# Transfer time of indirect DMAs in the offline scheduler's cost model, and which PE warm-up filler matmuls are emitted

A Trainium2 kernel in Tile, reviewed for correctness before it was run.

## The reference

~~~python
import jax
import jax.numpy as jnp
from jax import lax
import numpy as np
D_MODEL = 1024
BATCH = 1
SEQ = 1024
DEPTH = 2
D_MIX = D_MODEL
GROUP_WIDTH = D_MIX // 4
MLA_V_DIM = 64
MLA_HEADS = GROUP_WIDTH // MLA_V_DIM
MLA_NOPE_DIM = 64
MLA_ROPE_DIM = 32
MLA_QK_DIM = MLA_NOPE_DIM + MLA_ROPE_DIM
MLA_Q_LORA = 3 * D_MODEL // 16
MLA_KV_LORA = D_MODEL // 8
ROPE_THETA = 10000.0
ATTN_BLOCK = 128
POOL_WINDOWS = (2, 4, 8, 16)
POOL_GROUP = GROUP_WIDTH // len(POOL_WINDOWS)
HGRN_DK = 64
HGRN_DV = 64
HGRN_HEADS = GROUP_WIDTH // HGRN_DV
HGRN_CHUNK = 128
CONV_CH = GROUP_WIDTH
CONV_K = 31
N_EXPERT_GROUPS = 4
EXPERTS_PER_GROUP = 8
N_EXPERTS = N_EXPERT_GROUPS * EXPERTS_PER_GROUP
TOP_K = 2
D_EXPERT = D_MODEL // 2
MOE_BLOCK = 128
EPS = 1e-6
IN_SIZES = (MLA_Q_LORA, MLA_KV_LORA, MLA_ROPE_DIM, GROUP_WIDTH,
            HGRN_HEADS * HGRN_DK, HGRN_HEADS * HGRN_DK, HGRN_HEADS * HGRN_DV, HGRN_HEADS * HGRN_DV,
            2 * CONV_CH)
IN_COLS = sum(IN_SIZES)
IN_OFFSETS = tuple(int(v) for v in np.cumsum(IN_SIZES)[:-1])
kernel_name = 'hybrid_parallel_heads_hmoe'
def rms_norm(x, g):
    xf = x.astype(jnp.float32)
    y = xf * lax.rsqrt(jnp.mean(xf * xf, axis=-1, keepdims=True) + EPS)
    return (y * g.astype(jnp.float32)).astype(x.dtype)
def layer_norm(x, g, b):
    xf = x.astype(jnp.float32)
    mu = jnp.mean(xf, axis=-1, keepdims=True)
    var = jnp.mean(jnp.square(xf - mu), axis=-1, keepdims=True)
    y = (xf - mu) * lax.rsqrt(var + EPS)
    return (y * g.astype(jnp.float32) + b.astype(jnp.float32)).astype(x.dtype)
def rope_tables(positions):
    half = MLA_ROPE_DIM // 2
    inv_freq = ROPE_THETA ** (-jnp.arange(half, dtype=jnp.float32) / half)
    ang = positions.astype(jnp.float32)[..., None] * inv_freq
    return jnp.cos(ang)[:, :, None, :], jnp.sin(ang)[:, :, None, :]
def apply_rope(x, cos, sin):
    x1, x2 = jnp.split(x, 2, axis=-1)
    cos = cos.astype(x.dtype)
    sin = sin.astype(x.dtype)
    return jnp.concatenate([x1 * cos - x2 * sin, x1 * sin + x2 * cos], axis=-1)
def causal_attention(q, k, v):
    B, S, H, Dq = q.shape
    nb = S // ATTN_BLOCK
    qb = q.reshape(B, nb, ATTN_BLOCK, H, Dq).transpose(1, 0, 2, 3, 4)
    starts = jnp.arange(nb, dtype=jnp.int32) * ATTN_BLOCK
    kpos = jnp.arange(S, dtype=jnp.int32)
    scale = MLA_QK_DIM ** -0.5
    def block(args):
        qi, st = args
        s = jnp.einsum('bqhd,bkhd->bhqk', qi, k).astype(jnp.float32) * scale
        qpos = st + jnp.arange(ATTN_BLOCK, dtype=jnp.int32)
        s = jnp.where(kpos[None, :] <= qpos[:, None], s, -1e30)
        p = jax.nn.softmax(s, axis=-1).astype(v.dtype)
        return jnp.einsum('bhqk,bkhd->bqhd', p, v)
    o = lax.map(block, (qb, starts))
    return o.transpose(1, 0, 2, 3, 4).reshape(B, S, H, v.shape[-1])
def mla_mixer(cq, ckv, krope, cos, sin, q_a_g, w_uq, kv_a_g, w_ukv, q_g, k_g):
    B, S, _ = cq.shape
    q = (rms_norm(cq, q_a_g) @ w_uq).reshape(B, S, MLA_HEADS, MLA_QK_DIM)
    kv = (rms_norm(ckv, kv_a_g) @ w_ukv).reshape(B, S, MLA_HEADS, MLA_NOPE_DIM + MLA_V_DIM)
    k_nope, v = jnp.split(kv, [MLA_NOPE_DIM], axis=-1)
    k_rope = jnp.broadcast_to(krope[:, :, None, :], (B, S, MLA_HEADS, MLA_ROPE_DIM))
    k = jnp.concatenate([k_nope, k_rope], axis=-1)
    q = rms_norm(q, q_g)
    k = rms_norm(k, k_g)
    q = jnp.concatenate([q[..., :MLA_NOPE_DIM], apply_rope(q[..., MLA_NOPE_DIM:], cos, sin)], axis=-1)
    k = jnp.concatenate([k[..., :MLA_NOPE_DIM], apply_rope(k[..., MLA_NOPE_DIM:], cos, sin)], axis=-1)
    o = causal_attention(q, k, v)
    return o.reshape(B, S, MLA_HEADS * MLA_V_DIM)
def pool_mixer(u, w_pool, scale):
    B, S, _ = u.shape
    uf = u.astype(jnp.float32).reshape(B, S, len(POOL_WINDOWS), POOL_GROUP)
    cs = jnp.cumsum(uf, axis=1)
    t1 = jnp.arange(1, S + 1, dtype=jnp.float32)
    outs = []
    for gi, w in enumerate(POOL_WINDOWS):
        csg = cs[:, :, gi]
        lag = jnp.pad(csg, ((0, 0), (w, 0), (0, 0)))[:, :S]
        mean = (csg - lag) / jnp.minimum(t1, w)[None, :, None]
        outs.append(mean - uf[:, :, gi])
    pooled = jnp.stack(outs, axis=2).astype(u.dtype)
    y = jnp.einsum('bsgc,gcd->bsgd', pooled, w_pool)
    return y.reshape(B, S, GROUP_WIDTH) * scale
def gated_recurrence_chunked(q, k, v, logf):
    B, S, H, DK = q.shape
    DV = v.shape[-1]
    nc = S // HGRN_CHUNK
    def to_chunks(a):
        return a.reshape(B, nc, HGRN_CHUNK, H, a.shape[-1]).transpose(1, 0, 3, 2, 4)
    causal = jnp.tril(jnp.ones((HGRN_CHUNK, HGRN_CHUNK), dtype=bool))
    def step(state, inp):
        qc, kc, vc, lc = inp
        b = jnp.cumsum(lc, axis=2)
        o_inter = jnp.einsum('bhtd,bhdv->bhtv', qc * jnp.exp(b), state)
        diff = b[:, :, :, None, :] - b[:, :, None, :, :]
        decay = jnp.exp(jnp.where(causal[:, :, None], diff, -jnp.inf))
        a = jnp.einsum('bhtd,bhtsd,bhsd->bhts', qc, decay, kc)
        o_intra = jnp.einsum('bhts,bhsv->bhtv', a, vc)
        b_last = b[:, :, -1:, :]
        new_state = jnp.exp(b_last[:, :, 0, :])[..., None] * state + \
            jnp.einsum('bhsd,bhsv->bhdv', kc * jnp.exp(b_last - b), vc)
        return new_state, o_inter + o_intra
    state0 = jnp.zeros((B, H, DK, DV), jnp.float32)
    _, o = lax.scan(step, state0, (to_chunks(q), to_chunks(k), to_chunks(v), to_chunks(logf)))
    return o.transpose(1, 0, 3, 2, 4).reshape(B, S, H, DV)
def hgrn2_mixer(hq, hf, hi, hg, lb, out_g):
    B, S, _ = hq.shape
    q = jax.nn.silu(hq.astype(jnp.float32)).reshape(B, S, HGRN_HEADS, HGRN_DK)
    zf = hf.astype(jnp.float32).reshape(B, S, HGRN_HEADS, HGRN_DK)
    lbh = lb.reshape(HGRN_HEADS, HGRN_DK)
    logf = jnp.logaddexp(jnp.log(lbh), jnp.log1p(-lbh) + jax.nn.log_sigmoid(zf))
    k = -jnp.expm1(logf)
    v = hi.astype(jnp.float32).reshape(B, S, HGRN_HEADS, HGRN_DV)
    o = gated_recurrence_chunked(q, k, v, logf)
    g = hg.astype(jnp.float32).reshape(B, S, HGRN_HEADS, HGRN_DV)
    o = rms_norm(o, out_g) * jax.nn.silu(g)
    return o.reshape(B, S, GROUP_WIDTH).astype(hq.dtype)
def conformer_conv_mixer(u2, dw_w, dw_b, ln_g, ln_b):
    a, gate = jnp.split(u2, 2, axis=-1)
    u = a * jax.nn.sigmoid(gate)
    u = lax.conv_general_dilated(
        u, dw_w[:, None, :].astype(u.dtype), window_strides=(1,), padding=[(CONV_K - 1, 0)],
        dimension_numbers=('NWC', 'WIO', 'NWC'), feature_group_count=CONV_CH) + dw_b
    u = layer_norm(u, ln_g, ln_b)
    return jax.nn.silu(u)
def token_mixer(h, cos, sin, lb, w_in, q_a_g, w_uq, kv_a_g, w_ukv, q_g, k_g, w_pool, pool_scale,
                hgrn_out_g, dw_w, dw_b, ln_g, ln_b, w_out):
    z = h @ w_in
    cq, ckv, krope, u_pool, hq, hf, hi, hg, u_conv = jnp.split(z, list(IN_OFFSETS), axis=-1)
    y_mla = mla_mixer(cq, ckv, krope, cos, sin, q_a_g, w_uq, kv_a_g, w_ukv, q_g, k_g)
    y_pool = pool_mixer(u_pool, w_pool, pool_scale)
    y_hgrn = hgrn2_mixer(hq, hf, hi, hg, lb, hgrn_out_g)
    y_conv = conformer_conv_mixer(u_conv, dw_w, dw_b, ln_g, ln_b)
    y = jnp.concatenate([y_mla, y_pool, y_hgrn, y_conv], axis=-1)
    return y @ w_out
def hierarchical_moe(h, rg_w, rg_b, re_w, re_b, w1, w3, w2):
    B, S, D = h.shape
    N = B * S
    xf = h.reshape(N, D)
    g_logits = (xf @ rg_w).astype(jnp.float32) + rg_b
    g_prob = jax.nn.softmax(g_logits, axis=-1)
    g_idx = jnp.argmax(g_logits, axis=-1).astype(jnp.int32)
    g_w = jnp.take_along_axis(g_prob, g_idx[:, None], axis=-1)
    e_logits = ((xf @ re_w).astype(jnp.float32) + re_b).reshape(N, N_EXPERT_GROUPS, EXPERTS_PER_GROUP)
    e_logits = jnp.take_along_axis(e_logits, g_idx[:, None, None], axis=1)[:, 0]
    top_l, top_i = lax.top_k(e_logits, TOP_K)
    e_w = jax.nn.softmax(top_l, axis=-1) * g_w
    expert_id = (g_idx[:, None] * EXPERTS_PER_GROUP + top_i).reshape(-1).astype(jnp.int32)
    weight = e_w.reshape(-1)
    token = jnp.repeat(jnp.arange(N, dtype=jnp.int32), TOP_K)
    A = N * TOP_K
    order = jnp.argsort(expert_id)
    e_sorted = expert_id[order]
    tok_sorted = token[order]
    w_sorted = weight[order]
    counts = jax.ops.segment_sum(jnp.ones((A,), jnp.int32), expert_id, num_segments=N_EXPERTS)
    start = jnp.cumsum(counts) - counts
    padded = (counts + MOE_BLOCK - 1) // MOE_BLOCK * MOE_BLOCK
    padded_end = jnp.cumsum(padded)
    padded_start = padded_end - padded
    dest = padded_start[e_sorted] + jnp.arange(A, dtype=jnp.int32) - start[e_sorted]
    n_rows = (-(-A // MOE_BLOCK) + N_EXPERTS) * MOE_BLOCK
    n_blocks = n_rows // MOE_BLOCK
    row_tok = jnp.full((n_rows,), N, jnp.int32).at[dest].set(tok_sorted)
    row_w = jnp.zeros((n_rows,), jnp.float32).at[dest].set(w_sorted)
    blk_start = jnp.arange(n_blocks, dtype=jnp.int32) * MOE_BLOCK
    blk_expert = jnp.minimum(jnp.searchsorted(padded_end, blk_start, side='right'), N_EXPERTS - 1)
    x_pad = jnp.concatenate([xf, jnp.zeros((1, D), xf.dtype)], axis=0)
    def run_block(args):
        toks, wts, e = args
        xb = x_pad[toks]
        hb = jax.nn.silu(xb @ w1[e]) * (xb @ w3[e])
        return (hb @ w2[e]) * wts[:, None].astype(xb.dtype)
    yb = lax.map(run_block, (row_tok.reshape(n_blocks, MOE_BLOCK), row_w.reshape(n_blocks, MOE_BLOCK), blk_expert))
    y = jnp.zeros((N + 1, D), h.dtype).at[row_tok].add(yb.reshape(n_rows, D).astype(h.dtype))
    return y[:N].reshape(B, S, D)
def setup_inputs(seed: int = 0) -> dict:
    key = jax.random.key(seed)
    ks = jax.random.split(key, 32)
    f32 = jnp.float32
    L, D = DEPTH, D_MODEL
    def nrm(k, shape, scale):
        return jax.random.normal(k, shape, f32) * scale
    def gain(k, shape):
        return 1.0 + 0.02 * jax.random.normal(k, shape, f32)
    return {
        'x': nrm(ks[0], (BATCH, SEQ, D), 1.0),
        'c': nrm(ks[1], (BATCH, D), 1.0),
        'positions': jnp.arange(SEQ, dtype=jnp.int32)[None, :] + jax.random.randint(ks[2], (BATCH, 1), 0, 4096, dtype=jnp.int32),
        'w_ada': nrm(ks[3], (L, D, 6 * D), 0.5 * D ** -0.5),
        'b_ada': nrm(ks[4], (L, 6 * D), 0.02),
        'norm1_g': gain(ks[5], (L, D)),
        'norm2_g': gain(ks[6], (L, D)),
        'w_in': nrm(ks[7], (L, D, IN_COLS), D ** -0.5),
        'q_a_norm_g': gain(ks[8], (L, MLA_Q_LORA)),
        'w_uq': nrm(ks[9], (L, MLA_Q_LORA, MLA_HEADS * MLA_QK_DIM), MLA_Q_LORA ** -0.5),
        'kv_a_norm_g': gain(ks[10], (L, MLA_KV_LORA)),
        'w_ukv': nrm(ks[11], (L, MLA_KV_LORA, MLA_HEADS * (MLA_NOPE_DIM + MLA_V_DIM)), MLA_KV_LORA ** -0.5),
        'q_norm_g': gain(ks[12], (L, MLA_QK_DIM)),
        'k_norm_g': gain(ks[13], (L, MLA_QK_DIM)),
        'w_pool': nrm(ks[14], (L, len(POOL_WINDOWS), POOL_GROUP, POOL_GROUP), POOL_GROUP ** -0.5),
        'pool_scale': 1.0 + 0.1 * jax.random.normal(ks[15], (L, GROUP_WIDTH), f32),
        'hgrn_lb_logits': nrm(ks[16], (DEPTH, HGRN_HEADS * HGRN_DK), 1.0),
        'hgrn_out_norm_g': gain(ks[17], (L, HGRN_DV)),
        'conv_dw_w': nrm(ks[18], (L, CONV_K, CONV_CH), CONV_K ** -0.5),
        'conv_dw_b': nrm(ks[19], (L, CONV_CH), 0.02),
        'conv_ln_g': gain(ks[20], (L, CONV_CH)),
        'conv_ln_b': nrm(ks[21], (L, CONV_CH), 0.02),
        'w_out': nrm(ks[22], (L, D_MIX, D), D_MIX ** -0.5),
        'router_group_w': nrm(ks[23], (L, D, N_EXPERT_GROUPS), D ** -0.5),
        'router_group_b': nrm(ks[24], (L, N_EXPERT_GROUPS), 0.01),
        'router_expert_w': nrm(ks[25], (L, D, N_EXPERTS), D ** -0.5),
        'router_expert_b': nrm(ks[26], (L, N_EXPERTS), 0.01),
        'w1': nrm(ks[27], (L, N_EXPERTS, D, D_EXPERT), D ** -0.5),
        'w3': nrm(ks[28], (L, N_EXPERTS, D, D_EXPERT), D ** -0.5),
        'w2': nrm(ks[29], (L, N_EXPERTS, D_EXPERT, D), D_EXPERT ** -0.5),
    }
def reference(x, c, positions, w_ada, b_ada, norm1_g, norm2_g, w_in, q_a_norm_g, w_uq, kv_a_norm_g, w_ukv,
              q_norm_g, k_norm_g, w_pool, pool_scale, hgrn_lb_logits, hgrn_out_norm_g, conv_dw_w, conv_dw_b,
              conv_ln_g, conv_ln_b, w_out, router_group_w, router_group_b, router_expert_w, router_expert_b,
              w1, w3, w2):
    cos, sin = rope_tables(positions)
    lb_cum = jnp.cumsum(jax.nn.softmax(hgrn_lb_logits.astype(jnp.float32), axis=0), axis=0)
    lower_bounds = lb_cum - lb_cum[0:1]
    c_act = jax.nn.silu(c)
    for l in range(DEPTH):
        mod = (c_act @ w_ada[l] + b_ada[l])[:, None, :]
        sh1, sc1, g1, sh2, sc2, g2 = jnp.split(mod, 6, axis=-1)
        h = rms_norm(x, norm1_g[l]) * (1 + sc1) + sh1
        x = x + g1 * token_mixer(h, cos, sin, lower_bounds[l], w_in[l], q_a_norm_g[l], w_uq[l], kv_a_norm_g[l],
                                 w_ukv[l], q_norm_g[l], k_norm_g[l], w_pool[l], pool_scale[l], hgrn_out_norm_g[l],
                                 conv_dw_w[l], conv_dw_b[l], conv_ln_g[l], conv_ln_b[l], w_out[l])
        h = rms_norm(x, norm2_g[l]) * (1 + sc2) + sh2
        x = x + g2 * hierarchical_moe(h, router_group_w[l], router_group_b[l], router_expert_w[l],
                                      router_expert_b[l], w1[l], w3[l], w2[l])
    return x
_drawn_inputs = setup_inputs
def setup_inputs(seed=0):
    import zlib
    import numpy as np
    out = dict(_drawn_inputs(seed))
    spreads = {}
    factors = {'norm1_g': 5.495,
     'norm2_g': 3.164,
     'q_a_norm_g': 8.0,
     'kv_a_norm_g': 8.0,
     'q_norm_g': 8.0,
     'k_norm_g': 8.0,
     'hgrn_lb_logits': 3.436,
     'hgrn_out_norm_g': 8.0,
     'conv_dw_b': 6.476,
     'conv_ln_g': 27.343,
     'conv_ln_b': 25.124,
     'router_group_b': 8.0,
     'router_expert_b': 6.909}
    for name, (base, spread) in spreads.items():
        noise = np.random.default_rng([zlib.crc32(name.encode()), seed]).standard_normal(out[name].shape)
        drawn = base * np.exp(spread * noise) if base else spread * noise
        out[name] = jnp.asarray(drawn.astype(out[name].dtype))
    for name, factor in factors.items():
        out[name] = (out[name] * factor).astype(out[name].dtype)
    return out
~~~

## The kernel before

This version passed the check below.

Parts that the change does not touch are left out, as marked.

~~~python
import bisect
import collections
import contextlib
import functools
import heapq
import math
import random
from collections import deque
from contextlib import ExitStack
import numpy as np
import concourse.bass as bass
import concourse.tile as tile
from concourse import bass_utils, mybir
from concourse.masks import make_identity
from concourse.tensor_handle import PSumTensorHandle, SBTensorHandle
from concourse._compat import with_exitstack
F32 = mybir.dt.float32
F32R = mybir.dt.float32r
BF16 = mybir.dt.bfloat16
I32 = mybir.dt.int32
U32 = mybir.dt.uint32
U8 = mybir.dt.uint8
AF = mybir.ActivationFunctionType
ALU = mybir.AluOpType
AX = mybir.AxisListType
PSUM = bass.MemoryType.PSUM
DRAM = bass.MemoryType.DRAM
P = 128
S = 1024
D = 1024
L = 2
NT = S // P
KT = D // P
NE = 32
FE = 512
EPS = 1e-6
NEG = -1e30
HALF = 512
TPH = HALF // P
LEVELS = (128, 64, 32, 16, 8, 4, 2)
BIG = float(1 << 20)
MAXOVER = 16
NSLOT = 39
NRING = 7
NHP = 2
NMM = 5
LANES = 4
QK_SPARE = 4
WO_SPARE = 4
RES0 = 14
RES = 10
SPLIT_AHEAD = 3
H2 = "ACT"
NFIRST = 2
NWFIRST = 1
NAHEAD = 4
ADA = {
    0: ((80.0, None, tuple((0, g, True) for g in (2, 3, 4))), (0.0, ("qk", 0), ((0, 5, False), *((1, g, True) for g in range(6))))),
    1: ((80.0, None, ()), (0.0, ("qk", 0), ())),
}
IDLE = 0.5
LAG = ({}, {})
QK_GATE = (("conv", 1), ("yhgrn", 1))
IN_ORD = ("hq conv hv mla pool", "conv hq hv mla pool")
AHEAD = 3500.0
ROUNDS = 6
REBINDS = 20
SEEDS = (0, 0, 0)
NOISE = 500.0
SLOTS = {"slot": tuple(f"s{n}" for n in range(30)), "long": tuple(f"l{n}" for n in range(16)), "bank": tuple(f"b{n}" for n in range(7))}
LOOP = True
TABLES = {AF.Exp: "exp", AF.Ln: "ln", AF.Silu: "silu", AF.Sigmoid: "sigmoid", AF.Sin: "sin"}
ENGINES = ("PE", "Activation", "DVE", "Pool", "SP")
LATENCY = {
    "Activation": {"DVE": 140, "PE": 285, "Pool": 170, "Activation": 35, "SP": 160},
    "DVE": {"Activation": 128, "PE": 220, "Pool": 155, "DVE": 127, "SP": 155},
    "PE": {"Activation": 197, "DVE": 196, "Pool": 224, "PE": 0, "SP": 222},
    "Pool": {"Activation": 75, "DVE": 60, "PE": 136, "Pool": 102, "SP": 120},
}
TABLE_LOAD = 1283.0
TABLE_SLACK = 1300.0
DMA_RATE = 360.0
DMA_ISSUE = {"SP": 475.0, "Pool": 1038.0}
DMA_START = {"SP": 1100.0, "Pool": 2140.0}
DMA_DONE = 960.0
PE_TICK = 10240.0 / 3
PE_BUSY = 3340
PE_WARM = 4400
WARM_LEAD = 400.0
FILL = 216.0
PE_FORCE = 3700
FILL_RATE = 2.37
NEXT = mybir.DependencyInfo(mybir.DependencyClass.NoSync, mybir.DependencyReason.DATA)
AFTER = mybir.DependencyInfo(mybir.DependencyClass.Sync, mybir.DependencyReason.SCHED_ONLY)
class Op:
    def __init__(self, engine, method, args, kw):
        self.engine, self.method, self.args, self.kw = engine, method, args, kw
        self.outs, self.ins = [], []
        first = "out" not in kw
        for a in args:
            if isinstance(a, bass.AP):
                (self.outs if first else self.ins).append(a)
                first = False
        for n, a in kw.items():
            if isinstance(a, bass.IndirectOffsetOnAxis):
                self.ins.append(a.ap)
            elif isinstance(a, bass.AP):
                (self.outs if n in ("out", "accum_out") else self.ins).append(a)
        self.dma = "dma" in method
        self.in_order = False
        self.operands = [(a, False) for a in self.ins] + [(a, True) for a in self.outs]
@functools.lru_cache(maxsize=None)
def bits(offset, size, pattern):
    m = (1 << size) - 1
    for step, count in sorted(pattern):
        if count > 1 and step:
            step *= size
            one, m = m, 0
            block, n = one, 1
            while n * 2 <= count:
                block |= block << (step * n)
                n *= 2
            m = block
            for n in range(n, count):
                m |= one << (step * n)
    return m << (offset * size)
SIZE = {F32: 4, F32R: 4, I32: 4, U32: 4, BF16: 2, U8: 1}
def region(ap):
    pat = ap.ap
    if str(ap.space) == bass.MemoryType.DRAM:
        return 0, 1, (ap.offset, ap.offset + 1 + sum(abs(s) * (c - 1) for s, c in pat))
    step, count = pat[0]
    p, off = divmod(ap.offset, step) if step and step > 1 else (0, ap.offset)
    return p, p + count, bits(off, SIZE[ap.dtype], tuple(map(tuple, pat[1:])))
def meets(a, b):
    if a[0] >= b[1] or b[0] >= a[1]:
        return False
    if isinstance(a[2], tuple):
        return a[2][0] < b[2][1] and b[2][0] < a[2][1]
    return a[2] & b[2] != 0
def dependences(I, turn_of):
    seen, holder, last_turn, before, out, pe = {}, {}, {}, {}, [], {}
    for n, op in enumerate(I):
        D = set()
        R = [(ap.tensor.name, region(ap), w) for ap, w in op.operands if not ap.tensor.name.startswith("in_")]
        for name, r, w in R:
            psum = name.startswith("ps_")
            if name not in seen:
                seen[name] = []
                slot = turn_of.get(name)
                if slot is not None:
                    if slot in holder:
                        before[name] = [a[1] for a in seen[holder[slot]]]
                    holder[slot] = name
                    if slot[:2] in last_turn:
                        before.setdefault(name, []).append(last_turn[slot[:2]])
                    last_turn[slot[:2]] = n
                    D.update(before.get(name, ()))
            hits = [i for q, i, v in seen[name] if (w or v or psum) and (psum or meets(r, q))]
            D.update(hits or before.get(name, ()))
        for name, r, w in R:
            l = seen[name]
            if w and name.startswith("ps_"):
# ... lines 164 to 177 left out
def duration(op):
    e = op.engine
    out, src, method = op.outs[0], op.ins, op.method
    N = max(a.free_size() for a in (*src, out))
    if e == "Activation":
        more = len(op.outs) - 1 + sum(s.free_size() == 1 for s in src[1:])
        return 0.833 * N + (51.5 if str(src[0].space) == bass.MemoryType.PSUM else 94) + 93 * more
    if e == "DVE":
        if method == "memset":
            return (0.52 if out.dtype == BF16 else 1.042) * N + 8
        if method == "reciprocal":
            return 6.1 * N + 69
        scalar = method in ("tensor_scalar", "scalar_tensor_tensor", "tensor_tensor_scan")
        wide = [s for s in src if s.free_size() >= max(2, N // 2)]
        fast = not any(str(s.space) == bass.MemoryType.PSUM for s in (*wide, out)) and len(wide) < 2 and (method == "tensor_copy" or scalar)
        if method == "tensor_copy" and wide and str(wide[0].space) != bass.MemoryType.PSUM:
            fast = True
        return (0.52 if fast else 1.042) * N + 68 + (62 * (len(src) - len(wide)) if scalar and N > 1 else 0)
    if op.kw.get("op") == ALU.pow:
        return 165 * N + 300
    if method == "memset":
        return 0.83 * N + 40
    if method == "iota":
        return 1.8 * N + 40
    if method == "tensor_copy":
        return 3.6 * N + 60
    return 2.1 * N + 145
def pe_duration(op):
    w, mv = op.ins
    N, M, K = op.outs[0].free_size(), w.free_size(), w.ap[0][1]
    one, load = N / 2.4, M / 2.4
    passes = 1 if mv.dtype != F32 else 2 if op.method == "transpose" else 4
    if mv.dtype == F32R:
        load *= 2
    elif mv.dtype == BF16:
        load /= 4
    t = max(25.0, one + (passes - 1) * max(one, load)) + 2.7 * passes
    if mv.dtype == F32R:
        t += 15
    elif passes == 4:
        t = max(t, 4 * load + 11)
    return t, load, one, K / P * M / P * N * passes
def shares_port(op):
    if op.dma or op.engine not in ("DVE", "Pool"):
        return False
    chip = [a for a in op.ins if str(a.space) != bass.MemoryType.PSUM and a.free_size() > 1]
    if op.engine == "Pool":
        return bool(chip)
    if len(chip) > 1:
        return True
    near = all(str(a.space) != bass.MemoryType.PSUM for a in (*op.ins, *op.outs))
    return near and bool(chip) and op.method in ("tensor_copy", "tensor_scalar")
class Schedule:
    def __init__(self, I, turn_of, in_order, shared):
        n = self.n = len(I)
        self.I = I
        self.D = dependences(I, turn_of)
        self.E = [op.engine for op in I]
        self.dma = [op.dma for op in I]
        self.uses = {}
        for k, op in enumerate(I):
            for name in dict.fromkeys(ap.tensor.name for ap, _ in op.operands):
                if name in shared:
                    self.uses.setdefault(name, []).append(k)
        for name, l in self.uses.items():
            s = set(l)
            followed = {i for k in l for i in self.D[k]}
            self.uses[name] = (l, [k for k in l if not s.intersection(self.D[k])], [k for k in l if k not in followed])
        self.chain = set()
        last = {}
        for k, op in enumerate(I):
            if self.dma[k]:
                if not op.in_order:
                    continue
                q = "load"
            elif in_order[k]:
                q = self.E[k]
            else:
                continue
            if q in last:
                if last[q] not in self.D[k]:
                    self.D[k].append(last[q])
                self.chain.add((last[q], k))
            last[q] = k
        self.dur, self.transfer, self.pe = [0.0] * n, [0.0] * n, {}
        for k, op in enumerate(I):
            e = self.E[k]
            if self.dma[k]:
                sizes = [ap.nbytes() for ap, _ in op.operands if str(ap.space) != bass.MemoryType.DRAM and ap.dtype != I32]
                self.transfer[k] = min(sizes or [ap.nbytes() for ap, _ in op.operands]) / DMA_RATE
                self.dur[k] = DMA_ISSUE[e]
            elif e == "PE":
                self.pe[k] = pe_duration(op)
                self.dur[k] = self.pe[k][0]
            else:
                self.dur[k] = duration(op)
        self.port = [shares_port(op) for op in I]
        self.table = [TABLES.get(op.args[2]) if op.method == "activation" else None for op in I]
        self.share(())
    def delay(self, i, k):
        return DMA_DONE if self.dma[i] else LATENCY[self.E[i]].get(self.E[k], 150.0)
    def share(self, slots):
        before, after = [[] for _ in range(self.n)], [[] for _ in range(self.n)]
        self.before, self.after = before, after
        have = [set(l) for l in self.D]
        edges = [(i, k) for k in range(self.n) for i in self.D[k]]
        for l in slots:
            for a, b in zip(l, l[1:]):
                for k in self.uses[b][1]:
                    for i in self.uses[a][2]:
                        if i != k and i not in have[k]:
                            have[k].add(i)
                            edges.append((i, k))
        for i, k in edges:
            chained = (i, k) in self.chain
            t = 0.0 if chained and self.dma[i] else self.delay(i, k)
            before[k].append((i, t, chained))
            after[i].append((k, t, chained))
    def bind(self, got, slots, kinds_of, resident, kept):
        start, span = got[2], got[4]
        times = []
        for name, (l, _, _) in self.uses.items():
            a = min(start[k] for k in l)
            b = max(span[k][1] + DMA_DONE if span[k] else start[k] + self.dur[k] + 200 for k in l)
            times.append((-1.0 if name in resident else a, name, math.inf if name in kept else b))
        end = {name: b for _, name, b in times}
        for name in resident:
            end.setdefault(name, math.inf if name in kept else 0.0)
        taken = set(resident.values())
        free = {kind: [(0.0, s) for s in l if s not in taken] for kind, l in slots.items()}
        kind_of = {s: kind for kind, l in slots.items() for s in l}
        line = {}
        for name, s in resident.items():
            line[s] = [name] if name in self.uses else []
            if end[name] < math.inf:
                free[kind_of[s]].append((end[name], s))
        for f in free.values():
            heapq.heapify(f)
        where = {}
        users = {name: set(l) for name, (l, _, _) in self.uses.items()}
        for a, name, b in sorted(times):
            if name in resident:
                continue
            kinds = [q for q in kinds_of[name] if free[q]]
            if not kinds:
                return None
            q = next((q for q in kinds if free[q][0][0] <= a), min(kinds, key=lambda q: free[q][0]))
            skipped = []
            while free[q]:
                x = heapq.heappop(free[q])
                before = line.get(x[1], ())
                if not before or users[name].isdisjoint(self.uses[before[-1]][0]):
                    break
                skipped.append(x)
            else:
                return None
            for y in skipped:
                heapq.heappush(free[q], y)
            s = where[name] = x[1]
            line.setdefault(s, []).append(name)
            if b < math.inf:
                heapq.heappush(free[q], (b, s))
        return where, list(line.values())
    def critical(self):
        key = [0.0] * self.n
        for k in range(self.n - 1, -1, -1):
            b = max((key[s] + t for s, t, _ in self.after[k]), default=0.0)
            key[k] = b + self.dur[k] + ((DMA_START["SP"] + self.transfer[k]) if self.dma[k] else 0.0)
        return key
    def pick(self, waiting, ready, free, limit):
        best = None
        for r in ENGINES:
# ... lines 350 to 353 left out
            else:
                continue
            s = max(s, limit.get(r, 0.0))
            if best is None or s < best[0]:
                best = (s, r)
        return best
    def forward(self, key):
# ... lines 361 to 373 left out
        for _ in range(n):
# ... lines 375 to 377 left out
            W, A = waiting[r], ready[r]
# ... lines 379 to 404 left out
            if r == "PE":
                d, load, one, cols = self.pe[k]
                while fillers is not None and order[r]:
# ... lines 408 to 410 left out
                    if t + FILL * slow > s:
# ... lines 412 to 417 left out
                        columns[int(pe_end // PE_TICK)] += 512
                        continue
                    if columns[int(tick)] >= PE_WARM * (part + WARM_LEAD) / PE_TICK:
                        pe_end, last_pass = t + FILL, 0.0
                        continue
                    fillers.append(t)
                    pe_end, last_pass = t + FILL * slow, FILL
# ... lines 425 to 437 left out
            if self.dma[k]:
                x = max(s + DMA_START[r], queue)
                end = queue = x + self.transfer[k]
                span[k] = (x, end)
            for q, t, chained in self.after[k]:
# ... lines 443 to 447 left out
    def backward(self, key):
# ... lines 449 to 457 left out
        for _ in range(n):
# ... lines 459 to 461 left out
            W, A = waiting[r], ready[r]
# ... lines 463 to 470 left out
            if self.dma[k]:
                queue = max(at[k], queue) + self.transfer[k]
                issued = free[r] + dur[k]
                e = max(queue + DMA_START[r], issued)
# ... lines 475 to 484 left out
def solve(S, first, slots, kinds_of, resident, kept, seed):
# ... lines 486 to 490 left out
        key = S.backward(g[2])
        if got is None or g[0] < got[0]:
            got = g
    best = None
    for _ in range(REBINDS):
        bound = S.bind(got, slots, kinds_of, resident, kept)
        if bound is None:
            got = best[0]
            continue
        where, lines = bound
        S.share(lines)
        start, here = got[2], None
        for _ in range(3):
            key = S.backward(start)
            g = key and S.forward([k + rnd.uniform(-NOISE, NOISE) for k in key])
            if g is None:
                break
            start = g[2]
            if here is None or g[0] < here[0]:
                here = g
        if here is None:
            got = best[0]
            continue
        got = here
        if best is None or got[0] < best[0][0]:
            best = got, where
        elif got[0] > 1.02 * best[0][0]:
            got = best[0]
    return best
class Engine:
    def __init__(self, program, name, real):
        self.program, self.name, self.real = program, name, real
    def __getattr__(self, method):
        def call(*args, **kw):
            args = [a if isinstance(a, bass.AP) or not hasattr(a, "ap") or not callable(a.ap) else a.ap() for a in args]
            op = Op(self.name, method, args, kw)
            if self.program.direct:
                return self.program.make(op)
            op.in_order = self.program.in_order
            self.program.ops.append(op)
        return call
class Program:
    def __init__(self, tc):
        self.tc, self.nc = tc, tc.nc
        self.vector, self.scalar, self.gpsimd = (Engine(self, n, e) for n, e in (("DVE", tc.nc.vector), ("Activation", tc.nc.scalar), ("Pool", tc.nc.gpsimd)))
        self.tensor, self.sync = Engine(self, "PE", tc.nc.tensor), Engine(self, "SP", tc.nc.sync)
        self.engines = {e.name: e.real for e in (self.vector, self.scalar, self.gpsimd, self.tensor, self.sync)}
        self.direct = self.in_order = False
        self.ops = []
        self.made_of = {}
        self.real = {}
        self.views = {}
    @contextlib.contextmanager
    def ordered(self):
        self.in_order = True
        yield
        self.in_order = False
    def tile(self, name, shape, dt, space, make):
        handle = (PSumTensorHandle if space == PSUM else SBTensorHandle)(name, shape, dt)
        self.made_of[name] = make
        return handle.ap()
    def true(self, x):
        if isinstance(x, bass.IndirectOffsetOnAxis):
            return bass.IndirectOffsetOnAxis(ap=self.true(x.ap), axis=x.axis)
        if not isinstance(x, bass.AP) or x.tensor.name not in self.made_of:
            return x
        name = x.tensor.name
        if name not in self.real:
            self.real[name] = self.made_of[name](name)
        if (name, x.dtype) not in self.views:
            a = self.real[name]
            self.views[name, x.dtype] = (a if x.dtype == a.dtype else a.bitcast(x.dtype)).tensor
        return bass.AP(self.views[name, x.dtype], x.offset, x.ap)
    def make(self, op):
        f = getattr(self.engines[op.engine], op.method)
        return f(*(self.true(a) for a in op.args), **{n: self.true(a) for n, a in op.kw.items()})
    def emit(self, I, got, filler):
        _, order, start, held, span, fillers = got
        made = {}
        I, start, order = list(I), list(start), dict(order)
        for t in fillers:
            order["PE"] = order["PE"] + [len(I)]
            I.append(filler)
            start.append(t)
        order["PE"] = sorted(order["PE"], key=lambda k: start[k])
        with self.nc.allow_non_contiguous_dma(reason="small weights by channel"):
            for k in sorted(range(len(I)), key=lambda k: (start[k], k)):
                self.make(I[k])
                made[k] = self.nc.cur_bb.bb.instructions[-1]
        for l in order.values():
            for a, b in zip(l, l[1:]):
                self.tc.add_manual_dep(made[b], made[a].name, NEXT, reason="order")
        done = sorted((x[1], k) for k, x in enumerate(span) if x)
        for k in held:
            j = bisect.bisect_right(done, (start[k] - DMA_DONE + 80, len(I))) - 1
            if j >= 0 and start[done[j][1]] < start[k]:
                self.tc.add_manual_dep(made[k], made[done[j][1]].name, AFTER, reason="queue")
@with_exitstack
def hybrid_parallel_heads_hmoe(ctx: ExitStack, tc: tile.TileContext, d, out):
    nc = Program(tc)
    counter = [0]
    turn_of, turns = {}, {}
    def new(pool, shape, dt, tag, bufs=None):
        counter[0] += 1
        kw = {} if bufs is None else {"bufs": bufs}
        name = f"{tag}_{counter[0]}"
        n = turns.get((id(pool), tag), 0)
        turns[id(pool), tag] = n + 1
        turn_of[name] = (id(pool), tag, n % (bufs or 1))
        return nc.tile(name, shape, dt, None, lambda name: pool.tile(shape, dt, tag=tag, name=name, **kw))
    cp = ctx.enter_context(tc.tile_pool(name="const", bufs=1, side="left"))
    dp = ctx.enter_context(tc.tile_pool(name="dram", bufs=1, space=DRAM))
    pp = ctx.enter_context(tc.tile_pool(name="psum", bufs=1, space=PSUM))
    smp = ctx.enter_context(tc.tile_pool(name="small", bufs=1, side="left"))
    ap = ctx.enter_context(tc.tile_pool(name="arena", bufs=1, side="right", reuse_waits="tile"))
    def ctile(shape, dt, tag):
        return new(cp, shape, dt, tag)
    class Clock:
        PER = {"DVE": 1.05, "Activation": 0.84, "Pool": 2.2}
        def __init__(self):
            self.seen = 0
            self.last = 0.0
            self.floor = 0.0
            self.busy = {}
            self.access = {}
            self.free_at = {}
            self.before = {}
        def cost(self, op):
            e = op.engine
            out = op.outs[0]
            n = out.free_size()
            if op.dma:
                return min(out.nbytes(), op.ins[0].nbytes()) / 358.0, 2100.0
            if e == "PE":
                return max(25.0, n / 2.4 * ((2 if op.method == "transpose" else 4) if op.ins[1].dtype == F32 else 1)), 170.0
            n = max([n] + [a.free_size() for a in op.ins])
            per = self.PER.get(e, 1.0)
            if e == "Pool" and op.method in ("memset", "tensor_copy"):
                per = 1.0
            if e == "Pool" and op.kw.get("op") == ALU.pow:
                per = 165.0
            return n * per + 65, 180.0
        def place(self, op, t0):
            e = op.engine
            dur, lat = self.cost(op)
            start = self.floor
            marks = []
            for w, l in ((True, op.outs), (False, op.ins)):
                for ap in l:
                    name = ap.tensor.name
                    if str(ap.space) == bass.MemoryType.DRAM and name.startswith("in_"):
                        continue
                    p = ap.ap[0][0]
                    lo = ap.offset % p if p and str(ap.space) != bass.MemoryType.DRAM else ap.offset
                    hi = lo + 1 + sum(s * (c - 1) for s, c in (ap.ap[1:] if str(ap.space) != bass.MemoryType.DRAM else ap.ap))
                    start = max(start, self.before.get(name, 0.0))
                    for a, b, end, wr in self.access.get(name, ()):
                        if (w or wr) and a < hi and lo < b:
                            start = max(start, end)
                    marks.append((name, lo, hi, w))
            if op.dma:
                e = "DMA"
            B = self.busy.setdefault(e, [])
# ... lines 654 to 681 left out
    class Arena:
# ... lines 683 to 686 left out
        def __call__(self, shape, dt=F32, name="t"):
# ... lines 688 to 699 left out
            t = nc.tile(name, shape, dt, self.space, lambda name: pool.tile(shape, dt, tag=where[name], name=name, bufs=1))
# ... lines 701 to 722 left out
    def weave(streams):
        clock.advance()
        base = clock.last
        live = [[t * 1e3 + base, n, g] for n, (t, g) in enumerate(streams)]
        stuck = set()
        def key(s):
            return (s[0] + 1e3 * LAG[part[0] % 2].get(s[2].gi_code.co_name, 0.0), s[1])
        while live:
# ... lines 731 to 736 left out
            except StopIteration:
                live.remove(s)
                stuck.clear()
                clock.advance()
                continue
            if cost is None or cost is True:
                if cost:
# ... lines 744 to 746 left out
                stuck.add(s[1])
                continue
            clock.advance()
            s[0] = clock.last
# ... lines 751 to 761 left out
    def begin_part():
        clock.advance()
        clock.floor = clock.last = max((b[-1][1] for b in clock.busy.values()), default=0.0)
        nc.ops.clear()
        clock.seen = 0
    def end_part():
        clock.advance()
        I = list(nc.ops)
        S = Schedule(I, turn_of, [any(a <= k < b for a, b in in_order) for k in range(len(I))], slot_of)
# ... lines 771 to 795 left out
    warm = nc.tile("warm", [P, 512], F32, PSUM, lambda name: pp.tile([P, 512], F32, tag=name, name=name, bufs=1))
# ... lines 797 to 845 left out
    nc.vector.tensor_copy(cmaskt, tm5)
    for i, B in enumerate(LEVELS):
        h = B // 2
        tm4 = temp([P, 64], F32)
# ... lines 850 to 929 left out
    xd = [dp.tile([S, D], F32, tag=f"xd{l}", name=f"xd{l}") for l in range(L)]
    hd = [dp.tile([S, D], F32, tag=f"hd{l}", name=f"hd{l}") for l in range(L)]
    yd = [dp.tile([2 * S, D], F32, tag=f"yd{l}", name=f"yd{l}") for l in range(L)]
    md = [dp.tile([4, D], F32, tag=f"md{l}", name=f"md{l}") for l in range(L)]
    ysp = {n: [dp.tile([2, P, 2, HALF], F32, tag=f"y{n}{l}", name=f"y{n}{l}") for l in range(L)] for n in ("pool", "hgrn", "conv")}
    td = [dp.tile([P, 256], I32, tag=f"td{l}", name=f"td{l}") for l in range(L)]
    ts_ = [dp.tile([P, 256], I32, tag=f"ts{l}", name=f"ts{l}") for l in range(L)]
# ... lines 937 to 1057 left out
    def small_weights(l):
# ... lines 1059 to 1081 left out
        nc.sync.dma_start(w["n2"], d["norm2_g"][l].rearrange("(k p) -> p k", p=P))
        for j, n in enumerate(("conv_dw_b", "conv_ln_g", "conv_ln_b")):
            nc.sync.dma_start(w["cv"][:, j, :], d[n][l].rearrange("(b p) -> p b", p=P))
        nc.sync.dma_start(w["psc"], d["pool_scale"][l].rearrange("(b p) -> p b", p=P))
# ... lines 1086 to 1089 left out
        nc.sync.dma_start(w["ga"][:, 2:3], d["kv_a_norm_g"][l].rearrange("(p o) -> p o", o=1))
        for j, n in enumerate(("q_norm_g", "k_norm_g")):
            nc.sync.dma_start(w["gc"][0:64, j : j + 1], d[n][l, 0:64].rearrange("(p o) -> p o", o=1))
        nc.sync.dma_start(w["rw"][:, :, 0:4], d["router_group_w"][l].rearrange("(k p) g -> p k g", p=P))
        nc.sync.dma_start(w["rw"][:, :, 4:36], d["router_expert_w"][l].rearrange("(k p) g -> p k g", p=P))
        for j, n in enumerate(("q_norm_g", "k_norm_g")):
            nc.gpsimd.dma_start(w["gr"][:, j, :], d[n][l, 64:96].partition_broadcast(P))
        nc.gpsimd.memset(w["wp"], 0.0)
# ... lines 1098 to 1103 left out
    COLS = {"hq": (608, 512), "hv": (1120, 512), "conv": (1632, 512), "mla": (0, 352), "pool": (352, 256)}
    IN_ORDER = tuple(tuple((n, *COLS[n]) for n in o.split()) for o in IN_ORD)
# ... lines 1106 to 1137 left out
    def front(l, sw, ws, xs0, ew):
# ... lines 1139 to 1149 left out
        def norm(hf):
            yield from need((sa, 10))
            hT[hf] = [(sa([P, 2, HALF], F32R, "hTH"), sa([P, 2, HALF], F32R, "hTL")) for _ in range(KT // 2)]
            for t2 in range(TPH // 2):
                yield from need((sa, 1))
                F = sa([P, 4, 256], name="hf")
# ... lines 1156 to 1191 left out
        def chunk(hf, c0, C, feature, evac):
            n = (C // P) if feature else TPH
            W = HALF if feature else C
# ... lines 1195 to 1241 left out
        def mla_in(hf):
# ... lines 1243 to 1248 left out
            def evac(j, ps):
                i = hf * TPH + j
                z = st["z", i // 2][:, i % 2, :]
                nc.scalar.activation(z, ps[:, :352], AF.Copy)
                for a, (lo, hi) in enumerate(((0, 192), (192, 320), (320, 352))):
                    nc.scalar.activation(jk[:, : hi - lo], z[:, lo:hi], AF.Square, accum_out=st["ss"][:, i * 3 + a : i * 3 + a + 1])
            yield from chunk(hf, 0, 352, False, evac)
# ... lines 1256 to 1336 left out
        def pool_mix():
            yield from until(lambda: ("pool", 1) in done)
            N = S + 15
            for b in range(2):
# ... lines 1341 to 1345 left out
                for w in ((2, 4) if b == 0 else (2, 4, 8, 16)):
# ... lines 1347 to 1350 left out
                    for r in range(2):
                        if w != 2 ** (1 + 2 * b + r):
                            continue
                        sl = slice(64 * r, 64 * r + 64)
                        nc.vector.scalar_tensor_tensor(m[sl, :], a[sl, 15:], poolw[sl, b : b + 1], pu[b][sl, 16:], op0=ALU.mult, op1=ALU.subtract)
# ... lines 1356 to 1373 left out
        def hgrn(hf):
# ... lines 1375 to 1402 left out
            AT = [sa([P, 2, 2, 2, P], name="hAT") for _ in range(2)]
            Q = [sa([P, 2, TPH, 2, 64], name="hQ") for _ in range(2)]
            for a in (*AT, *Q):
                nc.gpsimd.memset(a, 0.0)
            def level(lv, B):
                h = B // 2
                X = sa([P, 2, HALF], name="hX")
# ... lines 1410 to 1424 left out
            def gram(lv, B, X):
                h = B // 2
                for cp in range(2):
                    G = bank(hp)
# ... lines 1429 to 1475 left out
            X = level(0, LEVELS[0])
            for lv, B in enumerate(LEVELS):
# ... lines 1478 to 1483 left out
                X = nxt
# ... lines 1485 to 1554 left out
        QK = {}
        vt = {}
        at = {}
        def prepare():
# ... lines 1559 to 1566 left out
            for w, g in ((wq[:, 0, :], ga[:, 0:1]), (wq[64:, 1, :], ga[64:, 1:2]), (wk, ga[:, 2:3])):
                nc.scalar.activation(w, w, AF.Copy, scale=g)
            for n, tb in enumerate((tq, tk)):
                for j, (t, o) in enumerate(((cos, 0), (sin, 16), (sin, 0), (cos, 16))):
                    nc.gpsimd.tensor_tensor(tb[:, j], t, sw["gr"][:, n, o : o + 16].unsqueeze(1).to_broadcast([P, NT, 16]), op=ALU.mult)
            at.update(wq=wq, wk=wk, wt=wt, tq=tq, tk=tk)
# ... lines 1573 to 1605 left out
        def qkv(i):
# ... lines 1607 to 1627 left out
            ps = bank(qp)
            for a, lo in enumerate((0, 64, 192)):
                nc.tensor.transpose(ps[:, a * P : (a + 1) * P], z[:, lo : lo + P], ident)
            nc.scalar.activation(ct, ps[:, :384], AF.Copy)
# ... lines 1632 to 1660 left out
            x1, x2 = qk[:, 0:4, 64:80], qk[:, 0:4, 80:96]
            for j, x in enumerate((x1, x2, x1, x2)):
                nc.gpsimd.tensor_tensor(rt[:, j], x, tq[:, j, i, :].unsqueeze(1).to_broadcast([P, 4, 16]), op=ALU.mult)
            nc.gpsimd.tensor_tensor(x1, rt[:, 0], rt[:, 1], op=ALU.subtract)
# ... lines 1665 to 1797 left out
        def project(hf):
# ... lines 1799 to 1809 left out
            for n in ("mla", "pool", "hgrn", "conv"):
                if n == "mla":
                    yy.append(y["mla", hf])
                    continue
                yield from need((sa, 3))
                H, Lo = sa([P, 2, HALF], F32R, "yH"), sa([P, 2, HALF], F32R, "yL")
# ... lines 1816 to 1901 left out
        def route(i, x):
# ... lines 1903 to 1973 left out
            E = new(smp, [P, 2, 32], F32, "E", 2)
# ... lines 1975 to 2008 left out
            W = sa([P, 1024], F32R, name="onehot")
# ... lines 2010 to 2061 left out
        K = sa([1, 1024], name="over")
# ... lines 2063 to 2077 left out
    PARTS = 12
# ... lines 2079 to 2105 left out
    class Block:
# ... lines 2107 to 2149 left out
        def down(self):
# ... lines 2151 to 2162 left out
            hp.free(*py)
            nc.gpsimd.indirect_dma_start(
                out=yd[self.l][:, :], out_offset=bass.IndirectOffsetOnAxis(ap=self.sid, axis=0), in_=y, in_offset=None,
                bounds_check=2 * S - 1, oob_is_err=False,
            )
            sa.free(y)
    TASKS = [("x", 0), ("u", 0, 0), ("u", 0, 1)]
# ... lines 2170 to 2172 left out
    TASKS = [t for t in TASKS if t[1] < NE]
    UPS = [t[1:] for t in TASKS if t[0] == "u"]
    ORDER = [(e_, up_part(i)) for e_, i in UPS[:SPLIT_AHEAD]]
# ... lines 2176 to 2182 left out
    def gather(l, xg, gid):
        nc.gpsimd.indirect_dma_start(
            out=xg, out_offset=None, in_=hd[l][:, :], in_offset=bass.IndirectOffsetOnAxis(ap=gid, axis=0),
            bounds_check=S - 1, oob_is_err=False,
        )
    def experts(l, ew, gidx, sidx, ovi):
# ... lines 2189 to 2199 left out
        def overflow(xg):
            n = tc.nc.values_load(nc.true(ovi[0:1, 16:17]), min_val=0, max_val=MAXOVER - 1)
            with tc.For_i(0, n, 1) as j:
# ... lines 2203 to 2210 left out
                def load(p, n=[0]):
                    raw = wblock(l, er, p, True)
                    n[0] += 1
                    if n[0] > 4:
                        tc.add_manual_dep(tc.nc.cur_bb.bb.instructions[-1], rows.name, AFTER, reason="queue")
# ... lines 2216 to 2279 left out
_INS = [
# ... lines 2281 to 2285 left out
_OUTS = [((1, 1024, 1024), "float32")]
def kernel(**inputs):
# ... lines 2288 to 2292 left out
    nc = _bacc.Bacc("TRN2", target_bir_lowering=False, num_devices=1)
    arrays, args = {}, {}
    for name in _INS:
        a = _np.ascontiguousarray(inputs[name])
# ... lines 2297 to 2299 left out
        args[name] = nc.dram_tensor(f"in_{name}_dram", a.shape, _mybir.dt.from_np(a.dtype), kind="ExternalInput").ap()
    outs = []
    for i, (shape, dtype) in enumerate(_OUTS):
        dt = _mybir.dt.from_np(_np.dtype(dtype))
        outs.append(nc.dram_tensor(f"out_{i}_dram", shape, dt, kind="ExternalOutput").ap())
    with _tile.TileContext(nc, schedule_with_timeline_sim=True) as tc:
        hybrid_parallel_heads_hmoe(tc, args, outs[0])
    r = _run(nc, [arrays], core_ids=[0])
    got = tuple(r.results[0][f"out_{i}_dram"] for i in range(len(_OUTS)))
    return got[0]
~~~

## The change

The offline scheduler should charge an indirect gather or scatter for the rows it really moves. The 2048 assignments over 32 expert blocks of 128 rows fill about half of each block, and the other indices are out of bounds and skipped, so `ROWS_USED = 0.5` scales `transfer` for `indirect_dma_start`. At emission, the filler matmuls that keep the PE clock warm are kept only if they start after the last write of their operands in that part, so no filler can come before its source data.

~~~diff
--- before.py
+++ after.py
@@ -79,8 +79,9 @@
 }
 TABLE_LOAD = 1283.0
 TABLE_SLACK = 1300.0
 DMA_RATE = 360.0
+ROWS_USED = 0.5
 DMA_ISSUE = {"SP": 475.0, "Pool": 1038.0}
 DMA_START = {"SP": 1100.0, "Pool": 2140.0}
 DMA_DONE = 960.0
 PE_TICK = 10240.0 / 3
@@ -264,8 +265,10 @@
             e = self.E[k]
             if self.dma[k]:
                 sizes = [ap.nbytes() for ap, _ in op.operands if str(ap.space) != bass.MemoryType.DRAM and ap.dtype != I32]
                 self.transfer[k] = min(sizes or [ap.nbytes() for ap, _ in op.operands]) / DMA_RATE
+                if op.method == "indirect_dma_start":
+                    self.transfer[k] *= ROWS_USED
                 self.dur[k] = DMA_ISSUE[e]
             elif e == "PE":
                 self.pe[k] = pe_duration(op)
                 self.dur[k] = self.pe[k][0]
@@ -567,9 +570,13 @@
     def emit(self, I, got, filler):
         _, order, start, held, span, fillers = got
         made = {}
         I, start, order = list(I), list(start), dict(order)
+        read = {a.tensor.name for a in filler.args[1:]}
+        since = max((start[k] for k, op in enumerate(I) if any(a.tensor.name in read for a in op.outs)), default=0.0)
         for t in fillers:
+            if t <= since:
+                continue
             order["PE"] = order["PE"] + [len(I)]
             I.append(filler)
             start.append(t)
         order["PE"] = sorted(order["PE"], key=lambda k: start[k])
~~~

## The check

The check is the build for the chip, then a run in the instruction-level simulator with its race detector on. The run must end, and the outputs must be finite and agree with the reference within bounds. The ways it can end:

A. it passes
B. a data race: two accesses to the same memory (SBUF, PSUM or DRAM) that nothing orders, a PSUM bank conflict among them
C. a semaphore race: a wait that different increments can meet, or an increment or clear that is not ordered with a wait and can change what the wait sees
D. deadlock or hang: instructions wait on each other for ever, whether the build finds the cycle, the simulator stops, or the run times out
E. NaN or inf turns up in an output or on the way
F. wrong values: finite, but they differ from the reference by more than the check allows
G. a read of memory that was never written or still holds another tile's data, or an access out of bounds
H. the build refuses the kernel: no space, an operand or instruction that the hardware rules do not allow, or a check of the builder such as low-precision accumulation
I. the chip stops the program with an error

## The review, before the run

**What the change can reach.** `ROWS_USED` is used only in `Schedule.__init__`, on `self.transfer[k]`. The trace-time `Clock.cost` does not use it, so `weave` records the same list of operations. Shapes, indices, dtypes, DMA sizes and arithmetic stay the same. What can move is start times, per-engine order, slot binding, filler times and the "queue" edges.

**Order of data.** `dependences` is built before any duration is used, and `forward` places operations under those edges. For PSUM tiles, `(w or v or psum) and (psum or meets(r, q))` orders every pair of accesses to one tile, reads included. Accumulation groups therefore keep their order under any timing. DRAM tensors such as `yd` and `hd` use range overlap, so scatters into one `yd[l]` remain ordered. Tile also adds its own semaphores from program order.

**Slots used again.** `bind` may now give different slots. `S.share(lines)` adds edges from the last uses of one tile to the first uses of the next on the same slot. `best = got, where` stores the schedule with the binding it was solved under. Emission sorts by `(start[k], k)`, so tiles on one tag are created in line order, and Tile's release covers the rest. No race or stale read follows from a shorter transfer.

**Deadlock.** The NEXT edges follow `order`, with the PE list sorted by `start`. The AFTER edges require `start[done[j][1]] < start[k]`. Both point forward in emission order, as do Tile's own dependences, so no cycle forms. A modelled DMA end that is too early makes a wait longer and does not remove it, because the wait is on real completion.

**The size rule.** A gather of `[128, 1024]` F32 is 524288 bytes, 1456 ns at 360 per ns, and now 728 ns. The I32 index operand is excluded from `sizes`. An indirect DMA with only I32 on chip takes the fallback, which is also harmless.

**Filler filter.**
- `read` comes from `filler.args[1:]`. If the matmul was built positionally with lhsT and rhs, these are APs with `.tensor.name`. If they were keywords, the set is empty and `since` is 0.0.
- A positional flag would raise an AttributeError. The visible code passes options by keyword, and `pe_duration` unpacks exactly two `op.ins`. The filler's definition is in lines left out.
- `since` is computed over the original operations before any filler is appended. `start` has one entry per operation then, so indices agree.
- The `continue` precedes all three appends, so `order`, `I` and `start` stay in step.
- In a part that never writes the operands, `default=0.0` drops at most a filler at time zero.
- A kept filler is emitted after every writer, so Tile gives it a read-after-write wait. Even a DMA-written operand is covered, although `since` is only the issue time.

**Fewer fillers.** `warm` is a scratch bank. The seven names in `SLOTS["bank"]` plus `warm` make eight, which is the PSUM capacity. If early fillers vanish, `warm` is merely created later under its own tag. The PE may run colder than modelled, which costs time only.

**Skipped rows.** A gather leaves out-of-bounds rows of `xg` unwritten, so those rows depend on how the block prepares its tile. That code is hidden and untouched. A new binding could change stale contents there if preparation were missing. The passing predecessor is only a weak hint that the rows are initialised or never read.

**Least trust.** The search in `solve` deserves the least trust. If the first `bind` or every first `forward` fails, `best[0]` is read while `best` is None and the build crashes. `bind` returns None only when no kind that the tile may use has a free slot, or the last tile of every free slot of the chosen kind shares an operation with the new one. With 30, 16 and 7 slots and only half the indirect transfer time removed, that is unlikely.

Chances: A 0.86, B 0.02, C 0.01, D 0.03, E 0.02, F 0.01, G 0.02, H 0.03, I 0.00.

Forecast: A

## The result

The version passed the check.

## An earlier try

An earlier version of this change read memory that it had not written, or went out of bounds:

~~~text
RuntimeError: Attempt to read data for sbuf tensor identb_2_284 (id: 60) accessed memory that's uninitialized
~~~

From that version to this one:

~~~diff
--- before.py
+++ after.py
@@ -565,19 +565,23 @@
             self.views[name, x.dtype] = (a if x.dtype == a.dtype else a.bitcast(x.dtype)).tensor
         return bass.AP(self.views[name, x.dtype], x.offset, x.ap)
     def make(self, op):
         f = getattr(self.engines[op.engine], op.method)
         return f(*(self.true(a) for a in op.args), **{n: self.true(a) for n, a in op.kw.items()})
     def emit(self, I, got, filler):
         _, order, start, held, span, fillers = got
         made = {}
         I, start, order = list(I), list(start), dict(order)
+        read = {a.tensor.name for a in filler.args[1:]}
+        since = max((start[k] for k, op in enumerate(I) if any(a.tensor.name in read for a in op.outs)), default=0.0)
         for t in fillers:
+            if t <= since:
+                continue
             order["PE"] = order["PE"] + [len(I)]
             I.append(filler)
             start.append(t)
         order["PE"] = sorted(order["PE"], key=lambda k: start[k])
         with self.nc.allow_non_contiguous_dma(reason="small weights by channel"):
             for k in sorted(range(len(I)), key=lambda k: (start[k], k)):
                 self.make(I[k])
                 made[k] = self.nc.cur_bb.bb.instructions[-1]
         for l in order.values():
~~~

## Which parts matter

Each of these was run through the same check:

- the change without its part at lines 268 to 268 (from `self.dur[k] = DMA_ISSUE[e]`) of the kernel before: passed the check
- the change without its part at lines 571 to 572 (from `for t in fillers:`) of the kernel before: read memory that it had not written, or went out of bounds ("RuntimeError: Attempt to read data for sbuf tensor identb_2_284 (id: 60) accessed memory that's uninitialized")

## Why

The place that decides is where fillers enter the program in `emit`. A filler is not among the operations passed to `Schedule`, so `dependences` gives it no edge to the writers of its operands. It is only a time in `fillers`, joined to `order["PE"]` and `I` at emission.

Instructions are then made by `for k in sorted(range(len(I)), key=lambda k: (start[k], k)):`. Tile derives its waits from the order in which instructions are made. A filler made after the write of its operand gets a wait. A filler made before it has no earlier write to wait for, and the NEXT edges on the PE order nothing against another engine's write.

The runs show this happening. With the scaled transfer but without the filter, the check stops with `accessed memory that's uninitialized` on `identb_2_284`. The earlier try is the same state, without the filter, and it fails on the same tile. With the filter the kernel passes.

In a part that writes the filler's operands, the filter is sufficient by the sort key. `since` is the largest `start[k]` over all operations of the part that write a tensor in `read`. A kept filler has `t > since`, so it sorts after every such writer. Equality would also be safe, because a filler's index is at least the original `len(I)` and the key breaks ties by `k`. The `<=` is therefore slightly stricter than needed. It does not matter that `since` is a start and not an end: it fixes the program order, and Tile's wait covers completion.

The bookkeeping stays in step. `continue` comes before all three appends, so the index put in `order["PE"]` is always that of the filler added to `I` and `start`. Skipping only the append to `I` or only the append to `start` would misalign them (not run). In a part that writes no operand of the filler, `default=0.0` keeps every filler after time zero, and safety there rests on the tiles having been written in an earlier part, which the printed code does not show.

The scaled transfer changes no data. `ROWS_USED` multiplies `self.transfer[k]`, which feeds `span`, `queue` and the priority keys. Real operations keep the edges of `dependences`, and the edges of `share` for reused slots, under any durations. The run without this part also passed, so the scaling is neither needed for correctness nor harmful once the filter is there.

The kernel before had neither part and passed, so its schedule happened to place no filler ahead of the first write of the operand bytes it reads. With the scaling alone that no longer held. How a change to indirect transfers moved a filler ahead of the write of `identb` is not settled, since most of `forward` and `end_part` is left out. The filler's definition is also left out. That the filter removes the failure is strong evidence that `filler.args[1:]` names the failing tile. A filter with an empty `read` would drop only fillers at time zero, and that case is not formally excluded.

## On a chip

The simulator pass does not show that the PE stays warm on a chip after early fillers are dropped, nor that half the rows is a fair price for an indirect DMA. The first rests on the Trainium skill, "TensorE: Matmul & The Clock Gate", where the activity window is free-running and its phase varies from run to run; for the second, nothing shown measures it.

## The review in hindsight

The forecast was right. The step that decided it is "A kept filler is emitted after every writer, so Tile gives it a read-after-write wait", together with the note that `continue` precedes all three appends. The runs confirm that this filter is what carries the check.

Two points fall short. The review wrote "No race or stale read follows from a shorter transfer" in its paragraph on slots, where it reasons only over operations that `dependences` knows; it lists filler times among what can move, but never says that the scaling alone could put a filler ahead of the write of its operands. Fillers are outside that list, and the scaling without the filter gave an uninitialised read of `identb_2_284`. It also named `solve` as least trusted, with a possible crash on `best[0]`, which it rightly called unlikely, while the place where the change fails without its filter is `emit`. There `I.append(filler)` followed by a sort on `start` shows that fillers are placed by time alone. For the same reason, the keyword case, "the set is empty and `since` is 0.0", deserved its consequence: nearly every early filler would be kept.

## What to carry to other kernels

When instructions are inserted into a schedule after its dependences were computed, check that each is emitted later than every write of its operands that it is meant to read, because a framework that derives waits from program order cannot wait for a write it has not yet seen. A cost-model constant that touches no data can still expose such an instruction: here the scaling alone turned a passing kernel into an uninitialised read. A previous pass does not show that a different schedule avoids the hazard.
